# A change to a kernel

A Trainium2 kernel in raw Bass. Each change is traced through the code before it is run; then its result is given, and at the end why.

## The inputs

From the reference program:

~~~python
D_MODEL = 1024
BATCH = 1
SEQ = 256
DEPTH = 2
N_MEM = 256
CONV_WIDTH = D_MODEL
CONV_KERNEL = 31
DIFF_HEADS = 8
DIFF_HEAD_DIM = D_MODEL // DIFF_HEADS // 2
ATTN_WIDTH = DIFF_HEADS * 2 * DIFF_HEAD_DIM
IN_COLS = 2 * CONV_WIDTH + 3 * ATTN_WIDTH + 2 * D_MODEL
Q_BLOCK = 128
ROPE_THETA = 10000.0
X_HEADS = 4
X_HEAD_DIM = D_MODEL // X_HEADS
N_GROUPS = 4
EXPERTS_PER_GROUP = 8
N_EXPERTS = N_GROUPS * EXPERTS_PER_GROUP
TOP_K = 2
EXPERT_FF = D_MODEL // 2
MOE_BLOCK = 128
RMS_EPS = 1e-6
LN_EPS = 1e-5
kernel_name = 'hybrid_conformer_diffattn_hmoe_encoder'
_drawn_inputs = setup_inputs
def setup_inputs(seed: int = 0) -> dict:
    key = jax.random.key(seed)
    ks = iter(jax.random.split(key, 40))
    def w(shape, fan_in):
        return jax.random.normal(next(ks), shape, jnp.float32) * (fan_in ** -0.5)
    def gain(shape):
        return 1.0 + 0.02 * jax.random.normal(next(ks), shape, jnp.float32)
    def small(shape, s):
        return s * jax.random.normal(next(ks), shape, jnp.float32)
    L, D = DEPTH, D_MODEL
    return {
        'x': jax.random.normal(next(ks), (BATCH, SEQ, D), jnp.float32),
        'mem': jax.random.normal(next(ks), (BATCH, N_MEM, D), jnp.float32),
        'positions': jnp.broadcast_to(jnp.arange(SEQ, dtype=jnp.int32), (BATCH, SEQ)),
        'norm_mix_g': gain((L, D)),
        'w_in': w((L, D, IN_COLS), D),
        'conv_dw': w((L, CONV_KERNEL, CONV_WIDTH), CONV_KERNEL),
        'conv_db': small((L, CONV_WIDTH), 0.02),
        'conv_ln_g': gain((L, CONV_WIDTH)),
        'conv_ln_b': small((L, CONV_WIDTH), 0.02),
        'w_conv_out': w((L, CONV_WIDTH, D), CONV_WIDTH),
        'lam_q1': small((L, DIFF_HEAD_DIM), 0.1),
        'lam_k1': small((L, DIFF_HEAD_DIM), 0.1),
        'lam_q2': small((L, DIFF_HEAD_DIM), 0.1),
        'lam_k2': small((L, DIFF_HEAD_DIM), 0.1),
        'subln_g': gain((L, 2 * DIFF_HEAD_DIM)),
        'w_attn_out': w((L, ATTN_WIDTH, D), ATTN_WIDTH),
        'w_out': w((L, D, D), D),
        'norm_mem_g': gain((L, D)),
        'norm_x_g': gain((L, D)),
        'w_xq': w((L, D, D), D),
        'w_xkv': w((L, D, 2 * D), D),
        'w_xo': w((L, D, D), D),
        'norm_ffn_g': gain((L, D)),
        'w_group': w((L, D, N_GROUPS), D),
        'b_group': small((L, N_GROUPS), 0.01),
        'w_router': w((L, D, N_EXPERTS), D),
        'b_router': small((L, N_EXPERTS), 0.01),
        'w1': w((L, N_EXPERTS, D, EXPERT_FF), D),
        'w3': w((L, N_EXPERTS, D, EXPERT_FF), D),
        'w2': w((L, N_EXPERTS, EXPERT_FF, D), EXPERT_FF),
        'final_norm_g': gain((D,)),
    }
def setup_inputs(seed=0):
    import zlib
    import numpy as np
    out = dict(_drawn_inputs(seed))
    spreads = {}
    factors = {'norm_x_g': 5.616, 'b_group': 3.303, 'final_norm_g': 2.925}
    for name, (base, spread) in spreads.items():
        noise = np.random.default_rng([zlib.crc32(name.encode()), seed]).standard_normal(out[name].shape)
        drawn = base * np.exp(spread * noise) if base else spread * noise
        out[name] = __import__('jax').numpy.asarray(drawn.astype(out[name].dtype))
    for name, factor in factors.items():
        out[name] = (out[name] * factor).astype(out[name].dtype)
    return out
~~~

## The kernel

This version passes the check below. Parts that the changes do not touch are left out, as marked.

~~~python
import math
from contextlib import ExitStack
import numpy as np
import concourse.bass as bass
from concourse import mybir
P = 128
F32 = mybir.dt.float32
F32R = mybir.dt.float32r
I32 = mybir.dt.int32
ALU = mybir.AluOpType
ACT = mybir.ActivationFunctionType
AX = mybir.AxisListType
LAYERS = 2
T = 256
TT = T // P
D = 1024
DC = D // P
# ... lines 18 to 22 left out
GROUPS = 4
PER_GROUP = 8
EXPERTS = GROUPS * PER_GROUP
FF = D // 2
FC = FF // P
SLAB = 512
RING = 6
PAIRS = EXPERTS // 2
CAP = 32
MAX_PASSES = T // CAP
HALVES = D // SLAB
R_LNG, R_LNB, R_MIX, R_MEM, R_X, R_FFN = range(6)
ROWS = 6
NR = GROUPS + EXPERTS
K_WR = DC * ROWS
K_RB = K_WR + DC * NR
K_SUB = K_RB + NR
K_LAM = K_SUB + 1
K_XG = K_LAM + 1
NPK = K_XG + DC
# ... lines 43 to 46 left out
C_IOTA = C_MEAN + P
# ... lines 48 to 66 left out
SLABS = ["xk0", "a0", "g0", "a1", "g1", "q0", "q1", "k0", "k1", "v0", "v1", "gc0", "gc1", "ga0", "ga1",
         "xk1", "ao0", "ao1", "co0", "co1", "wo0", "wo1", "xv0", "xv1", "xq0", "xq1", "xo0", "xo1"]
# ... lines 69 to 76 left out
BANKS = 8
# ... lines 78 to 80 left out
EARLY_JOBS = (["xk.0", "xk.1"] + pairs("nm") + pairs("wf") + ["a.0", "a.1", "g.0", "g.1", "a.2", "a.3", "g.2", "g.3"]
              + pairs("f.0") + ["q.0"] + pairs("f.1") + ["q.1", "q.2", "y.0", "y.1", "q.3", "y.2", "y.3", "k.0", "k.1", "k.2"]
              + pairs("ct") + ["k.3"] + pairs("v."))
JOBS = list(EARLY_JOBS)
for _j in range(ATTN_STEPS // 2):
# ... lines 86 to 92 stand in the diff
        banks = (0, 1, 2, 3, 4, 6, 7) if job in EARLY_JOBS else (0, 1) if job.startswith("gate") else (0, 1, 2, 3)
        b = min(banks, key=lambda x: at[x])
        at[b] = n
        used[b] += 1
# ... lines 97 to 103 stand in the diff
        for j in range(4):
            at[f"{kind}.{j}"] = QUARTERS * SLABS.index(f"{kind}{j // 2}") + (1, 3)[j % 2]
    for kind in ("a", "g", "v", "xv", "wo", "xo"):
        for j in range(4):
            at[f"{kind}.{j}"] = QUARTERS * SLABS.index(f"{kind}{j // 2}") + 3
# ... lines 109 to 112 left out
def bank(job):
    return WHERE[job][0]
def turn(job):
    return WHERE[job][1]
# ... lines 117 to 121 left out
class Chain:
# ... lines 123 to 128 left out
    def after(self, n):
        self.eng.wait_ge(self.sem, n)
    def link(self, ins):
        self.after(self.note(ins))
# ... lines 133 to 171 left out
def encoder(nc, consts, x, mem, positions, norm_mix_g, w_in, conv_dw, conv_db, conv_ln_g, conv_ln_b, w_conv_out,
# ... lines 173 to 175 left out
    with ExitStack() as ctx:
# ... lines 177 to 183 left out
        uT = sb("uT", [P, DC, T])
# ... lines 185 to 192 left out
        small = sb("small", [P, 224])
        npass_i = sb("npass_i", [P, 1], I32)
        ps = ctx.enter_context(nc.psum_tensor("ps", [P, 8, SLAB], F32))
# ... lines 196 to 205 left out
        u_s = o_s = m_s = x_s = xo_s = (xsplit[:, 2], xsplit[:, 3])
# ... lines 207 to 230 left out
        uN = rows(6)
# ... lines 232 to 236 left out
        iota = cst[:, C_IOTA:C_IOTA + CAP]
        par = cur[:, 0:K_WR].rearrange("p (c r) -> p c r", c=DC)
        wr = cur[:, K_WR:K_RB].rearrange("p (c n) -> p c n", c=DC)
# ... lines 240 to 242 left out
        expert_gain = cur[:, K_XG:NPK]
# ... lines 244 to 260 left out
        nmx = small[:, 0:32].rearrange("p (s c) -> p s c", s=ATTN_STEPS)
        sm = small[:, 32:64].rearrange("p (s c) -> p s c", s=ATTN_STEPS)
        ssq = small[:, 66:82]
        ss = small[:, 82:84]
        xnm = small[:, 84:92].rearrange("p (s c) -> p s c", s=XHEADS)
        xsm = small[:, 92:100].rearrange("p (s c) -> p s c", s=XHEADS)
        cnt1 = small[:, 100:101]
        thr7 = small[:, 101:108]
        mss = small[:, 112:114]
# ... lines 270 to 275 stand in the diff
        def rt(*shape):
            n = int(np.prod(shape))
            a = rbuf[:, roff[0]:roff[0] + n]
# ... lines 279 to 284 left out
        logit = rt(TT, NR)
# ... lines 286 to 303 left out
        tok_w = rt(TT, EXPERTS)
        tok_w2 = rt(TT, EXPERTS)
        picked = rt(TT, EXPERTS)
        rank = rt(TT, EXPERTS)
        roff[0] = 0
        rbuf = big[:, 3, :]
        sel = rt(TT, 2, CAP)
        spread = rt(TT, 2, 2, CAP)
        xe = rt(DC, 2 * CAP)
        up_t = rt(FC, 2, CAP)
        rbuf = big[:, 4, :]
        roff[0] = 0
        y_sb = rt(SLAB)
        scat = rt(2, T)
        up_sb = rt(SLAB)
        silu_t = rt(FC, 2, CAP)
# ... lines 320 to 336 left out
        sel_ready, spread_ready, xg_done, gt_done, xe_ready, scat_ready, up_half, up_done, up_out, upt_done, silu_ready, \
            upt_ready, y_done, y_out, added = (sem("moe_" + n) for n in (
                "select_ready", "spread_ready", "gathered", "spread_turned", "tokens_ready", "scatter_ready",
                "up_first_half", "up_done", "up_out", "up_turned", "silu_ready", "hidden_ready", "down_done", "down_out", "added"))
        fin_g, fin_ss, fin_var, fin_sq, fin_ch, fin_out, out_done = (sem("final_" + n) for n in (
            "gain_in", "squares", "variance", "root", "chain", "rows_ready", "stored"))
# ... lines 343 to 347 left out
        unread = [sum(WHERE[j][0] == b for j in UNFREED) for b in range(BANKS)]
        full = [layered(USED[b], f"bank_full_{b}") for b in range(BANKS)]
        free = [layered(USED[b] - unread[b], f"bank_free_{b}") for b in range(BANKS)]
        dch, ach = sem("vector_chain"), sem("scalar_chain")
        cur_ready = layered(2, "layer_params_ready")
        ups_used = layered(2, "layer_up_halves_used")
        w_hi, w_lo, w_used = (layered(NQ, "weights_" + n) for n in ("high", "low", "used"))
        hi_ready, lo_ready = layered(2 * DC + 4, "operand_high_ready"), layered(2 * DC + 4, "operand_low_ready")
# ... lines 356 to 362 stand in the diff
        ln_var, ln_root, ln_y = layered(1, "ln_variance"), layered(1, "ln_root"), layered(TT, "ln_scaled")
        qraw_ready, rope_full, rope_ready = (layered(8, n) for n in ("rope_raw_ready", "rope_turned", "rope_ready"))
# ... lines 365 to 370 left out
        o_var, o_root, o_norm = (layered(1, "subln_" + n) for n in ("variance", "root", "ready"))
        xk_ready, xv_ready, merged_ready, xq_ready = (layered(4, n) for n in (
            "xk_ready", "xv_ready", "merged_ready", "xq_ready"))
        h_ready = layered(8, "h_ready")
# ... lines 375 to 382 left out
        def slab_source(name, L):
            kind, half = name[:-1], int(name[-1])
# ... lines 385 to 411 left out
        def _(sp):
# ... lines 413 to 443 left out
            for L in range(LAYERS):
# ... lines 445 to 462 left out
                passes = sp.value_load(npass_i[0:1, 0:1], min_val=1, max_val=MAX_PASSES)
# ... lines 464 to 469 left out
            for s in range(TT):
                sp.wait_ge(fin_out, s + 1)
                sp.dma_start(out[0, s * P:(s + 1) * P, :], uN[:, s, :]).then_inc(out_done, 16)
            sp.wait_ge(out_done, 16 * TT)
        @block.gpsimd
        def _(pool):
# ... lines 476 to 485 left out
            for i in range(LAYERS):
                src = memT[:].rearrange("p c t -> p (c t)") if i == 0 else big[:, 1 + i, :]
                pool.dma_start(mem_t_dram[(i - 1) % LAYERS], src).then_inc(st_msto, 16)
# ... lines 489 to 521 left out
        def _(act):
# ... lines 523 to 525 left out
            for row, s in ((R_LNG, conv_ln_g), (R_LNB, conv_ln_b), (R_MIX, norm_mix_g), (R_MEM, norm_mem_g),
                           (R_X, norm_x_g), (R_FFN, norm_ffn_g)):
                act.dma_start(prow[row:row + 1], s.rearrange("(o l) d -> o l d", o=1)).then_inc(par_in, 16)
# ... lines 529 to 535 left out
            for s in range(TT):
                act.activation(uT[:, s * FC:(s + 1) * FC, :].rearrange("p c t -> p (c t)"), memN[:, s, :], ACT.Square,
                               accum_out=mss[:, s:s + 1]).then_inc(st_mss, 1)
# ... lines 539 to 543 left out
            act.activation(small[:, 108:112], small[:, 104:108], ACT.Exp).then_inc(st_exp, 1)
            u = act.alloc_register("act_unit")
            act.reg_mov(u, 0)
            def evac(job, dst, func=ACT.Copy, scale=1.0):
                b = bank(job)
                act.wait_ge(*due(full[b], turn(job)))
                src = ps[:, b, :]
                if len(dst.shape) == 3:
                    src = src.rearrange("p (c t) -> p c t", c=2)
                return act.activation(dst, src, func, scale=scale)
            act.wait_ge(x_in, 16)
            for L in range(LAYERS):
# ... lines 556 to 568 left out
                def squares(n):
                    for s in range(TT):
                        if n > 0:
                            act.wait_ge(*due(h_ready, 4 * (n - 1) + 3 + s))
                        act.activation(uN[:, s, :], h[:, s, :], ACT.Square,
                                       accum_out=ss[:, s:s + 1]).then_inc(n_ss, 1)
                    root(n)
                def root(n):
                    act.wait_ge(*due(n_var, n + 1))
                    act.activation(ss, ss, ACT.Sqrt).then_inc(n_root, 1)
                def scale_rows(n, tiles):
                    act.wait_ge(*due(n_inv, n + 1))
# ... lines 581 to 588 stand in the diff
                            ins = act.activation(dst[:, 2 * j + c, :], ps[:, b, c * T:(c + 1) * T], ACT.Copy,
                                                 scale=par[:, 2 * j + c, row:row + 1])
                            if c == 0:
                                ins.then_inc(n_turned, 1)
                            else:
                                ins.then_inc(free[b], 1)
                def turned_high(kind, dst, row):
                    for j in range(4):
                        b = bank(f"{kind}{j}")
                        act.wait_ge(*due(full[b], turn(f"{kind}{j}")))
                        for c in range(2):
                            act.activation(dst[0][:, 2 * j + c, :], ps[:, b, c * T:(c + 1) * T], ACT.Copy,
                                           scale=par[:, 2 * j + c, row:row + 1]).then_inc(hi_ready, 1)
                def out(job, dst, ready, n, func=ACT.Copy, scale=1.0):
# ... lines 603 to 606 left out
                    act.sem_inc(free[bank(job)], 1)
# ... lines 608 to 615 left out
                else:
                    act.wait_ge(added, act.snap(u))
                    act.activation(uN[:, 1, :], h_sum(1), ACT.Square, accum_out=ss[:, 1:2]).then_inc(n_ss, 1)
                    act.wait_ge(row_taken, L)
                    act.activation(uN[:, 0, :], h[:, 0, :], ACT.Square, accum_out=ss[:, 0:1]).then_inc(n_ss, 1)
# ... lines 621 to 628 left out
                act.wait_ge(*due(cur_ready, 1))
                turned_high("nm", u_s, R_MIX)
                for j in range(4):
                    ahead(f"wf{j}")
                    b = bank(f"wf{j}")
                    act.wait_ge(*due(full[b], turn(f"wf{j}")))
# ... lines 635 to 637 left out
                    act.sem_inc(free[b], 1)
# ... lines 639 to 642 left out
                def y_out(half):
                    for b in range(TT):
                        out(f"y.{2 * half + b}", y_conv[:, b, half * SLAB:(half + 1) * SLAB], conv_y, 2 * half + b + 1)
                def silu_columns():
                    for j in range(4):
                        b = bank(f"ct{j}")
                        act.wait_ge(*due(full[b], turn(f"ct{j}")))
                        for c in range(2):
# ... lines 651 to 655 left out
                            else:
                                ins.then_inc(free[b], 1)
# ... lines 658 to 702 left out
                for j in range(4):
                    act.wait_ge(*due(full[bank(f"oT{j}")], turn(f"oT{j}")))
# ... lines 705 to 712 left out
                for j in range(4):
                    act.wait_ge(*due(free[bank(f"ct{j}")], turn(f"ct{j}")))
# ... lines 715 to 723 left out
                def xexp(hd):
                    act.wait_ge(*due(xnm_ready, hd + 1))
                    for s in range(TT):
                        act.activation(E[:, hd % 2, s, :], ps[:, 4 + hd % 2, s * T:(s + 1) * T], ACT.Exp,
                                       bias=xnm[:, hd, s:s + 1], accum_out=xsm[:, hd, s:s + 1]).then_inc(xexp_ready, 1)
# ... lines 729 to 742 left out
                xexp(2)
                xturn(1)
                xexp(3)
# ... lines 746 to 753 stand in the diff
                                   h[:, s, :].rearrange("t (k p c) -> t k p c", k=2, c=DC // 2), ACT.Copy,
                                   scale=ss[:, s:s + 1]).then_inc(n_ready_act, 1)
                act.wait_ge(*due(r_diff, 1))
# ... lines 757 to 760 left out
                passes = act.value_load(npass_i[0:1, 0:1], min_val=1, max_val=MAX_PASSES)
                def pair():
                    n = act.snap(u)
# ... lines 764 to 768 left out
                    act.activation(up_sb.rearrange("t (c p) -> t p c", c=FC), ps[:, 1, :].rearrange("t (p c) -> t p c", c=FC),
                                   ACT.Copy).then_inc(up_out, 1)
                    act.wait_ge(upt_done, n + 1)
                    a4 = ps[:, 2, :].rearrange("p (f e w s) -> p f e w s", f=FC, e=2, w=2)
                    act.activation(silu_t, a4[:, :, :, 0, :], ACT.Silu).then_inc(silu_ready, 1)
                    act.reg_add(u, u, 1)
# ... lines 775 to 787 left out
            act.wait_ge(added, act.snap(u))
            for s in range(TT):
                act.activation(uT[:, s * FC:(s + 1) * FC, :].rearrange("p c t -> p (c t)"), h_sum(s), ACT.Square,
                               accum_out=ss[:, s:s + 1]).then_inc(fin_ss, 1)
            act.wait_ge(fin_var, 1)
            act.activation(ss, ss, ACT.Sqrt).then_inc(fin_sq, 1)
        @block.vector
        def _(dve):
# ... lines 796 to 815 left out
            dve.tensor_scalar(mss, mss, 1.0 / D, RMS_EPS, ALU.mult, ALU.add).then_inc(st_mvar, 1)
# ... lines 817 to 828 left out
            dve.tensor_reduce(small[:, 104:108], lp, AX.X, ALU.add).then_inc(st_dot, 1)
# ... lines 830 to 840 left out
            for j in range(4):
                for i in range(LAYERS):
                    gain = pk[:, i, 0:K_WR].rearrange("p (c r) -> p c r", c=DC)[:, 2 * j:2 * j + 2, R_MEM]
                    dst = memT if i == 0 else chunks(1 + i)
                    ins = dve.tensor_tensor(dst[:, 2 * j:2 * j + 2, :],
                                            ps[:, j, :].rearrange("p (c t) -> p c t", c=2),
                                            gain.unsqueeze(2).to_broadcast([P, 2, T]), ALU.mult)
# ... lines 848 to 851 left out
            for L in range(LAYERS):
# ... lines 853 to 860 left out
                def low_ahead(job):
                    low_to(LAST_QUARTER[job] + SPLITS)
                def both(job):
                    return ps[:, bank(job), :].rearrange("p (c t) -> p c t", c=2)
# ... lines 865 to 871 stand in the diff
                    dve.reciprocal(ss, ss).then_inc(n_inv, 1)
                    dve.wait_ge(*due(n_inv, n + 1))
                def norm(n):
# ... lines 875 to 882 stand in the diff
                                          ALU.mult).then_inc(free[bank(job)], 1)
                def low(job, dst, c, n, have, scale, ready):
# ... lines 885 to 889 left out
                def turned_low(kind, dst, row, n):
                    for c in range(DC):
                        low(f"{kind}{c // 2}", dst, c, 1, (hi_ready, n + 2 * (c // 2) + 2), par[:, c, row:row + 1], lo_ready)
                        if c % 2:
                            dve.wait_ge(*due(lo_ready, n + c + 1))
                            dve.sem_inc(free[bank(f"{kind}{c // 2}")], 1)
# ... lines 896 to 900 left out
                if L > 0:
                    dve.wait_ge(added, dve.snap(u))
                    dve.tensor_copy(h[:, 0, :], h_sum(0)).then_inc(row_taken, 1)
                    dve.wait_ge(row_taken, L)
                dve.tensor_copy(cur[:, 0:K_WR], pk[:, L, 0:K_WR]).then_inc(cur_ready, 1)
                dve.wait_ge(*due(cur_ready, 1))
# ... lines 907 to 911 left out
                def gated(j):
                    job, s, half = f"a.{j}", j % 2, j // 2
                    low_ahead(f"g.{j}")
                    dve.wait_ge(*due(sig_ready, j + 1))
                    dve.wait_ge(*due(full[bank(job)], turn(job)))
# ... lines 917 to 919 left out
                    dve.sem_inc(free[bank(job)], 1)
                def products(half):
                    for b in range(TT):
                        for r in range(2):
                            job = f"f.{half}{2 * b + r}"
                            dve.wait_ge(*due(full[bank(job)], turn(job)))
# ... lines 926 to 928 left out
                            dve.tensor_tensor(prods[r][0:PROD, b, cols], ps[0:PROD, bank(job), :], taps_f[0:PROD, r, cols],
                                              ALU.mult).then_inc(free[bank(job)], 1)
                def row_stats():
# ... lines 932 to 939 left out
                    dve.tensor_scalar(ln_rs, ln_mv[:, :, 1], LN_EPS, None, ALU.add).then_inc(ln_var, 1)
# ... lines 941 to 954 left out
                dve.tensor_copy(cur[:, K_WR:NPK], pk[:, L, K_WR:NPK]).then_inc(cur_ready, 1)
                dve.wait_ge(*due(cur_ready, 2))
# ... lines 957 to 959 left out
                for j in range(8):
# ... lines 961 to 970 left out
                    dve.tensor_tensor(dst, rt1, rt2, ALU.add).then_inc(rope_ready, 1)
# ... lines 972 to 985 left out
                for s in range(ATTN_STEPS):
# ... lines 987 to 998 left out
                    dve.scalar_tensor_tensor(amix[:, s % 2, :], E[:, s % 2, 0, :], rc[:, 0:1], etmp, ALU.mult,
                                             ALU.add).then_inc(a_ready, 1)
                    if s % 2 == 1:
                        job = f"gate.{s // 2}"
                        g, j = ((gate_c, s // 2) if s < 8 else (gate_a, s // 2 - 4))
                        dve.wait_ge(*due(full[bank(job)], turn(job)))
                        dve.tensor_copy(g[:, 2 * j:2 * j + 2, :], both(job)).then_inc(gate_raw, 1)
                        dve.wait_ge(*due(gate_raw, s // 2 + 1))
                        dve.sem_inc(free[bank(job)], 1)
# ... lines 1008 to 1011 left out
                dve.tensor_scalar(ssq, ssq, 1.0 / P, LN_EPS, ALU.mult, ALU.add).then_inc(o_var, 1)
# ... lines 1013 to 1018 left out
                for j in range(4):
                    low(f"oT{j}", o_s, 2 * j, 2, (hi_ready, DC + j + 1), sub_col, lo_ready)
                    dve.wait_ge(*due(lo_ready, DC + j + 1))
                    dve.sem_inc(free[bank(f"oT{j}")], 1)
# ... lines 1023 to 1028 left out
                for j in range(4):
                    job = f"ao.{j}"
                    low_ahead(job)
                    dve.wait_ge(*due(full[bank(job)], turn(job)))
                    mg[j] = ch.note(dve.tensor_tensor(merged[:, 2 * j:2 * j + 2, :], both(job),
                                                      gate_a[:, 2 * j:2 * j + 2, :], ALU.mult))
                    ch.after(mg[j])
                    dve.sem_inc(free[bank(job)], 1)
                for j in range(4):
                    job = f"co.{j}"
                    low_ahead(job)
                    dve.wait_ge(*due(full[bank(job)], turn(job)))
                    g = gate_c[:, 2 * j:2 * j + 2, :]
                    ch.link(dve.tensor_tensor(g, both(job), g, ALU.mult))
                    dve.sem_inc(free[bank(job)], 1)
                    m = merged[:, 2 * j:2 * j + 2, :]
                    hi, lo = (d[:, 2 * j:2 * j + 2, :] for d in m_s)
                    dve.tensor_tensor(hi, m, g, ALU.add).then_inc(m_hi, 1)
# ... lines 1047 to 1054 stand in the diff
                        hs = h[:, s, half * SLAB:(half + 1) * SLAB]
                        dve.tensor_tensor(hs, hs, ps[:, bank(job), :], ALU.add).then_inc(h_ready, 1)
                        dve.wait_ge(*due(h_ready, base + j + 1))
                        dve.sem_inc(free[bank(job)], 1)
                dve.wait_ge(*due(merged_ready, 4))
                dve.sem_inc(ahead_free, 1)
                add_to_h("wo.", 0)
                norm(1)
                low_ahead("xv.0")
                turned_low("nx", x_s, R_X, DC + 4)
                low_ahead("xv.2")
                for j in range(3):
                    low_ahead(f"xq.{j}")
                def xmax(hd):
                    dve.wait_ge(*due(xs_full, hd + 1))
                    dve.tensor_reduce(xnm[:, hd, :], ps[:, 4 + hd % 2, :].rearrange("p (s k) -> p s k", s=TT), AX.X,
# ... lines 1071 to 1077 left out
                def px_out(hd):
                    job = f"px{hd}"
                    dve.wait_ge(*due(full[bank(job)], turn(job)))
                    hi, lo = (d[:, 2 * hd:2 * hd + 2, :] for d in xo_s)
# ... lines 1082 to 1085 left out
                    dve.sem_inc(free[bank(job)], 1)
                xmax(0)
                xscale(0)
                low_ahead("xq.3")
                low_to(QUARTERS * (len(SLABS) - 1))
                for hd in range(1, XHEADS):
                    xmax(hd)
                    xscale(hd)
                    if hd >= 2:
# ... lines 1095 to 1111 stand in the diff
                dve.tensor_tensor(d_g, lg, over(m_g, GROUPS), ALU.subtract).then_inc(r_diff, 1)
                ch.link(dve.tensor_tensor(eq_g, lg, over(m_g, GROUPS), ALU.is_equal))
                ch.link(dve.tensor_tensor(eq_g, eq_g, desc(GROUPS), ALU.mult))
                ch.link(dve.tensor_reduce(mx_g, eq_g, AX.X, ALU.max))
                ch.link(dve.tensor_tensor(oh_g, eq_g, over(mx_g, GROUPS), ALU.is_equal))
                ch.link(dve.tensor_scalar(oh_g, oh_g, -1.0, 1e30, ALU.add, ALU.mult))
                for s in range(TT):
                    ch.link(dve.tensor_tensor(masked[:, s, :].rearrange("p (g e) -> p g e", g=GROUPS),
                                              logit[:, s, GROUPS:NR].rearrange("p (g e) -> p g e", g=GROUPS),
                                              oh_g[:, s, :].unsqueeze(2).to_broadcast([P, GROUPS, PER_GROUP]), ALU.add))
                for top, oh in ((top1, oh1), (top2, oh2)):
                    ch.link(dve.tensor_reduce(top, masked, AX.X, ALU.max))
                    ch.link(dve.tensor_tensor(first, masked, over(top, EXPERTS), ALU.is_equal))
                    ch.link(dve.tensor_tensor(first, first, desc(EXPERTS), ALU.mult))
                    ch.link(dve.tensor_reduce(mx_e, first, AX.X, ALU.max))
                    ch.link(dve.tensor_tensor(oh, first, over(mx_e, EXPERTS), ALU.is_equal))
                    if oh is oh1:
                        ch.link(dve.scalar_tensor_tensor(masked, oh1, -3e30, masked, ALU.mult, ALU.add))
                dve.tensor_tensor(gap, top2, top1, ALU.subtract).then_inc(r_gap, 1)
                dve.tensor_tensor(picked, oh1, oh2, ALU.add).then_inc(r_mask, 1)
                dve.wait_ge(*due(r_exp, 1))
                ch.link(dve.tensor_reduce(g_w, e_g, AX.X, ALU.add))
                ch.link(dve.reciprocal(g_w, g_w))
                dve.wait_ge(*due(r_gexp, 1))
                ch.link(dve.tensor_scalar(w_1, e_gap, 1.0, None, ALU.add))
# ... lines 1137 to 1139 left out
                ch.link(dve.tensor_tensor(tok_w, oh1, over(w_1, EXPERTS), ALU.mult))
                ch.link(dve.tensor_tensor(tok_w2, oh2, over(w_2, EXPERTS), ALU.mult))
                ch.link(dve.tensor_tensor(tok_w, tok_w, tok_w2, ALU.add))
                rkb = ps[:, bank("rank"), :]
                dve.wait_ge(*due(full[bank("rank")], turn("rank")))
                ch.link(dve.tensor_scalar(rank, rkb[:, 0:TT * EXPERTS].rearrange("p (s e) -> p s e", s=TT), float(D), 1.0,
# ... lines 1146 to 1151 stand in the diff
                                          cnt1.to_broadcast([P, MAX_PASSES - 1]), ALU.is_lt))
                ch.link(dve.tensor_reduce(cnt1, thr7, AX.X, ALU.add))
# ... lines 1154 to 1184 stand in the diff
            dve.wait_ge(fin_sq, 1)
            fc.link(dve.reciprocal(ss, ss))
            dve.wait_ge(fin_g, 16)
            dve.wait_ge(added, dve.snap(u))
            for s in range(TT):
                dve.scalar_tensor_tensor(uN[:, s, :], h_sum(s), ss[:, s:s + 1],
                                         memT[:, 0:FC, :].rearrange("p c t -> p (c t)"), ALU.mult,
                                         ALU.mult).then_inc(fin_out, 1)
        @block.tensor
        def _(pe):
# ... lines 1195 to 1204 left out
            def turn_rows(dst, src, j):
# ... lines 1206 to 1217 left out
            for L in range(LAYERS):
                due = layer_counts(L)
                def begin(job):
                    if turn(job) > 1:
                        pe.wait_ge(*due(free[bank(job)], turn(job) - 1))
                    return ps[:, bank(job), :]
                owed = []
                def settle():
                    for job in owed:
                        pe.wait_ge(*due(full[bank(job)], turn(job)))
                        pe.sem_inc(w_used, 1)
                    owed.clear()
                def used(last, job, more=()):
                    if job is None:
                        last.then_inc(w_used, 1)
                    else:
                        last.then_inc(full[bank(job)], 1)
# ... lines 1235 to 1248 left out
                def col_jobs(kind, slab, jobs, xs, after=None, have=None):
                    q = QUARTERS * SLABS.index(slab)
                    for n, j in enumerate(jobs):
# ... lines 1252 to 1256 left out
                        if after:
                            after(j)
                def row_jobs(kind, slab, jobs, xs, after=None, have=None):
                    q0 = QUARTERS * SLABS.index(slab)
                    dst = [begin(f"{kind}{j}") for j in jobs]
                    for c in range(QUARTERS):
                        q = q0 + c
                        hi, lo = split_quarter(q, 0), split_quarter(q, 1)
                        pe.wait_ge(*due(w_hi, q + 1))
                        if have is not None:
                            pe.wait_ge(*due(have[0], have[1] + (c + 1) * have[2]))
                        for s in range(TT):
                            for k in range(2):
                                xh, xl = (d[:, 2 * c + k, s * P:(s + 1) * P] for d in xs)
                                pe.matmul(dst[s], xh, hi[:, k, :], start=(c == 0 and k == 0), stop=False)
                                pe.matmul(dst[s], xl, hi[:, k, :], start=False, stop=False)
                        settle()
                        pe.wait_ge(*due(w_lo, q + 1))
                        for s in range(TT):
                            for k in range(2):
                                last = pe.matmul(dst[s], xs[0][:, 2 * c + k, s * P:(s + 1) * P], lo[:, k, :],
                                                 start=False, stop=(c == QUARTERS - 1 and k == 1))
# ... lines 1279 to 1288 stand in the diff
                settle()
                pe.wait_ge(*due(n_ready, 1))
                pe.wait_ge(*due(n_ready_act, 1))
                turn_norm("nm", uN)
                def taps_transform():
                    pe.wait_ge(taps_landed, L * 48 + 48)
                    for r in range(2):
                        for half in range(HALVES):
                            job = f"wf{2 * r + half}"
                            dst = begin(job)
                            pe.matmul(dst[0:PROD, :], taps_m[:, r * PROD:(r + 1) * PROD],
                                      taps_in[:, half * SLAB:(half + 1) * SLAB], start=True,
                                      stop=True).then_inc(full[bank(job)], 1)
                def forward(half):
                    for b in range(TT):
                        for r in range(2):
                            job = f"f.{half}{2 * b + r}"
                            dst = begin(job)
                            pe.wait_ge(*due(glu_ready, 2 * half + 2))
                            for s in range(TT):
                                last = pe.matmul(dst[0:PROD, :], fwd[b][s][:, r * PROD:(r + 1) * PROD],
                                                 glu[:, s, half * SLAB:(half + 1) * SLAB], start=(s == 0), stop=(s == TT - 1))
                            last.then_inc(full[bank(job)], 1)
                def backward(half):
                    for b in range(TT):
                        job = f"y.{2 * half + b}"
                        dst = begin(job)
                        for r in range(2):
                            pe.wait_ge(*due(free[bank(f"f.{half}{2 * b + r}")], turn(f"f.{half}{2 * b + r}")))
                            last = pe.matmul(dst, inv[r], prods[r][0:PROD + 1 - r, b, half * SLAB:(half + 1) * SLAB],
                                             start=(r == 0), stop=(r == 1))
                        last.then_inc(full[bank(job)], 1)
                def turn_conv():
                    pe.wait_ge(*due(ln_y, TT))
                    for j in range(4):
                        turn_rows(begin(f"ct{j}"), y_conv, j).then_inc(full[bank(f"ct{j}")], 1)
# ... lines 1325 to 1327 left out
                row_jobs("a.", "a1", (2, 3), u_s)
                row_jobs("g.", "g1", (2, 3), u_s)
                forward(0)
                def rotate(j):
                    pe.wait_ge(*due(qraw_ready, j + 1))
                    if j >= 1:
                        pe.wait_ge(*due(rope_ready, j))
                    pe.matmul(ps[:, ROPE_BANK, :], rot, qraw[:, j % 2].rearrange("p c t -> p (c t)"), start=True,
                              stop=True).then_inc(rope_full, 1)
                def after_q(j):
                    if j == 0:
                        forward(1)
                    else:
                        rotate(j - 1)
                    if j >= 2:
                        backward(j - 2)
                def after_k(j):
                    rotate(j + 3)
                    if j == 2:
                        turn_conv()
                col_jobs("q.", "q0", (0, 1), u_s, after_q)
# ... lines 1349 to 1355 stand in the diff
                    hd, t = s // TT, s % TT
                    if s >= 2:
# ... lines 1358 to 1403 left out
                for j in range(4):
# ... lines 1405 to 1409 left out
                    last.then_inc(full[bank(f"oT{j}")], 1)
# ... lines 1411 to 1445 left out
                def xvalues(hd):
# ... lines 1447 to 1454 left out
                    last.then_inc(full[bank(f"px{hd}")], 1)
                col_jobs("xq.", "xq0", (0, 1), x_s, have=(lo_ready, DC + 4, 1))
                def xq_job(j):
                    dst = begin(f"xq.{j}")
# ... lines 1459 to 1467 left out
                for hd in range(2, XHEADS + 2):
                    if hd < XHEADS:
                        xscores(hd)
                    if hd - 1 < XHEADS:
# ... lines 1472 to 1493 stand in the diff
                                  start=True, stop=True)
                pe.wait_ge(*due(r_mask, 1))
                dst = ps[:, bank("rank"), :]
# ... lines 1497 to 1500 left out
                pe.matmul(dst[:, 2 * EXPERTS:3 * EXPERTS], mean_m, picked[:, 1, :], start=False,
                          stop=True).then_inc(full[bank("rank")], 1)
                def pair(first=False):
                    n = pe.snap(u)
                    pe.wait_ge(sel_ready, n + 1)
                    for c in range(DC):
                        for s in range(TT):
                            last = pe.matmul(ps[:, 0, c * 2 * CAP:(c + 1) * 2 * CAP], uN[:, s, c * P:(c + 1) * P],
                                             sel[:, s].rearrange("p e s -> p (e s)"), start=(s == 0), stop=(s == TT - 1))
                    last.then_inc(xg_done, 1)
                    pe.wait_ge(spread_ready, n * 2 + 2)
                    for s in range(TT):
                        last = pe.transpose(ps[:, 2, s * P:(s + 1) * P],
                                            spread[:, s].rearrange("p e w s -> p (e w s)"), ident)
                    last.then_inc(gt_done, 1)
                    pe.wait_ge(xe_ready, n + 1)
# ... lines 1517 to 1544 left out
                    pe.wait_ge(upt_ready, n + 1)
                    for e in range(2):
                        pe.wait_ge(down_in[e], n * 16 + 16)
                    for f in range(FC):
                        for j in range(4):
                            e, half = j // 2, j % 2
# ... lines 1551 to 1554 left out
                    last.then_inc(y_done, 1)
                    pe.wait_ge(y_done, n + 1)
                    pe.sem_inc(freed[1], 2)
                    pe.wait_ge(y_out, n + 1)
# ... lines 1559 to 1569 left out
                passes = pe.value_load(npass_i[0:1, 0:1], min_val=1, max_val=MAX_PASSES)
# ... lines 1571 to 1592 left out
~~~

## The check

Each version is built for the chip and then run in the instruction-level simulator with its race detector on. The run must end, and the outputs must be finite and agree with the reference within bounds. A version can fail by a data race, a semaphore race, a deadlock, NaN or inf, wrong values, a read of memory that it has not written, or a refusal by the build. The simulator fills memory that was never written with NaN and refuses most reads of bytes that still belong to an earlier tile.

## Change 1, to the kernel above

~~~diff
--- before.py
+++ after.py
@@ -86,7 +86,7 @@
     JOBS += [f"gate.{_j}"]
 JOBS += ["xk.2"] + pairs("oT") + ["xk.3"] + pairs("ao.") + pairs("co.") + pairs("wo.")
 JOBS += ["xv.0", "xv.1"] + pairs("nx") + ["xv.2", "xv.3"] + pairs("xq.") + pairs("px") + pairs("xo.") + pairs("nf")
-JOBS += ["router", "rank"]
+JOBS += ["router0", "router1", "rank"]
 def banks_of_jobs():
     where, used, at = {}, [0] * BANKS, [-1] * BANKS
     for n, job in enumerate(JOBS):
@@ -97,7 +97,7 @@
         where[job] = (b, used[b])
     return where, used
 WHERE, USED = banks_of_jobs()
-UNFREED = ("router", "rank")
+UNFREED = ("router0", "router1", "rank")
 def last_quarters():
     at = {}
     for kind in ("q", "k", "xk", "ao", "co", "xq"):
@@ -270,6 +270,7 @@
         ln_stats = small[:, 120:144].rearrange("p (s h w) -> p s h w", s=TT, h=HALVES)
         ln_mv = small[:, 144:148].rearrange("p (s w) -> p s w", s=TT)
         ln_rs = small[:, 148:150]
+        half_ss = small[:, 152:156].rearrange("p (s h) -> p s h", s=TT)
         ahead_buf = [[big[:, b, :].rearrange("p (c n) -> p c n", c=DC // 2) for b in half] for half in ((0, 5), (1, 2))]
         rbuf = work
         roff = [0]
@@ -356,7 +357,7 @@
         mem_hi, mem_lo, m_hi, xo_hi = (layered(4, n) for n in ("memory_high", "memory_low", "merged_high", "cross_high"))
         conv_hi_ready, conv_lo_ready = (layered(1, n) for n in ("conv_high_ready", "conv_low_ready"))
         n_ss, n_var, n_root, n_inv, n_ready, n_turned, n_ready_act = (layered(c, "norm_" + n) for c, n in (
-            (3 * TT, "squares"), (3, "variance"), (3, "root"), (3, "root_inverse"), (2, "first_rows_ready"),
+            (4 * TT, "squares"), (3, "variance"), (3, "root"), (3, "root_inverse"), (2, "first_rows_ready"),
             (2, "columns_ready"), (2 + TT, "other_rows_ready")))
         sig_ready, glu_ready, taps_ready, conv_y, ln_out = (layered(4, n) for n in (
             "glu_sigmoid_ready", "glu_ready", "conv_taps_transformed", "conv_rows_ready", "ln_silu_ready"))
@@ -581,8 +582,12 @@
                     for s in tiles:
                         act.activation(uN[:, s, :], h[:, s, :], ACT.Copy,
                                        scale=ss[:, s:s + 1]).then_inc(n_ready_act, 1)
-                def turned(kind, dst, row):
-                    for j in (1, 3):
+                def half_squares(half):
+                    for s in range(TT):
+                        act.wait_ge(*due(h_ready, 4 + 2 * half + s + 1))
+                        act.activation(uN[:, s, half * SLAB:(half + 1) * SLAB], h[:, s, half * SLAB:(half + 1) * SLAB], ACT.Square,
+                                       accum_out=half_ss[:, s, half:half + 1]).then_inc(n_ss, 1)
+                def turned(kind, dst, row, j):
                         b = bank(f"{kind}{j}")
                         act.wait_ge(*due(full[b], turn(f"{kind}{j}")))
                         for c in range(2):
@@ -746,8 +751,11 @@
                 xturn(2)
                 xturn(3)
                 split_to(NQ)
-                squares(2)
-                turned("nf", uT, R_FFN)
+                half_squares(0)
+                turned("nf", uT, R_FFN, 1)
+                half_squares(1)
+                turned("nf", uT, R_FFN, 3)
+                root(2)
                 act.wait_ge(*due(n_inv, 3))
                 for s in range(TT):
                     act.activation(uN[:, s, :].rearrange("t (k c p) -> t k p c", k=2, c=DC // 2),
@@ -865,7 +873,9 @@
                 def bcast(job, n, row):
                     return par[:, n:n + 2, row].unsqueeze(2).to_broadcast([P, 2, T])
                 def variance(n):
-                    dve.wait_ge(*due(n_ss, TT * (n + 1)))
+                    dve.wait_ge(*due(n_ss, TT * (n + 1) if n < 2 else 4 * TT))
+                    if n == 2:
+                        ch.link(dve.tensor_reduce(ss, half_ss, AX.X, ALU.add))
                     dve.tensor_scalar(ss, ss, 1.0 / D, RMS_EPS, ALU.mult, ALU.add).then_inc(n_var, 1)
                 def inverse(n):
                     dve.wait_ge(*due(n_root, n + 1))
@@ -875,8 +885,7 @@
                     variance(n)
                     inverse(n)
                     dve.tensor_scalar(uN[:, 0, :], h[:, 0, :], ss[:, 0:1], None, ALU.mult).then_inc(n_ready, 1)
-                def turned(kind, dst, row):
-                    for j in (0, 2):
+                def turned(kind, dst, row, j):
                         job = f"{kind}{j}"
                         dve.wait_ge(*due(full[bank(job)], turn(job)))
                         dve.tensor_tensor(dst[:, 2 * j:2 * j + 2, :], both(job), bcast(job, 2 * j, row),
@@ -1047,8 +1056,8 @@
                     ch.link(dve.tensor_tensor(m, m, g, ALU.add))
                     dve.wait_ge(*due(m_hi, j + 1))
                     dve.tensor_tensor(lo, m, hi.bitcast(F32), ALU.subtract).then_inc(merged_ready, 1)
-                def add_to_h(kind, base):
-                    for j in range(4):
+                def add_to_h(kind, base, jobs=range(4)):
+                    for j in jobs:
                         job, s, half = f"{kind}{j}", j % 2, j // 2
                         low_ahead(job)
                         dve.wait_ge(*due(full[bank(job)], turn(job)))
@@ -1095,17 +1104,21 @@
                         px_out(hd - 2)
                 px_out(2)
                 px_out(3)
-                add_to_h("xo.", 4)
+                add_to_h("xo.", 4, (0, 1))
+                low_ahead("xo.2")
+                turned("nf", uT, R_FFN, 0)
+                add_to_h("xo.", 4, (2, 3))
+                turned("nf", uT, R_FFN, 2)
                 variance(2)
-                turned("nf", uT, R_FFN)
                 inverse(2)
                 def over(a, n):
                     return a.unsqueeze(2).to_broadcast([P, TT, n])
                 def desc(n):
                     return cst[:, C_DESC + EXPERTS - n:C_DESC + EXPERTS].unsqueeze(1).to_broadcast([P, TT, n])
-                dve.wait_ge(*due(full[bank("router")], turn("router")))
                 for s in range(TT):
-                    ch.link(dve.scalar_tensor_tensor(logit[:, s, :], ps[:, bank("router"), s * NR:(s + 1) * NR],
+                    dve.wait_ge(*due(full[bank(f"router{s}")], turn(f"router{s}")))
+                for s in range(TT):
+                    ch.link(dve.scalar_tensor_tensor(logit[:, s, :], ps[:, bank(f"router{s}"), 0:NR],
                                                      ss[:, s:s + 1], rb, ALU.mult, ALU.add))
                 lg = logit[:, :, 0:GROUPS]
                 ch.link(dve.tensor_reduce(m_g, lg, AX.X, ALU.max))
@@ -1146,6 +1159,29 @@
                                           ALU.mult, ALU.add))
                 ch.link(dve.tensor_tensor(rank, rank, picked, ALU.mult))
                 ch.link(dve.tensor_scalar(rank, rank, -1.0, None, ALU.add))
+                def two(tokens, i):
+                    return tokens[:, :, 2 * i:2 * i + 2] if isinstance(i, int) else tokens[:, :, bass.ds(i * 2, 2)]
+                def pair_head(n, i):
+                    dve.tensor_tensor(sel, two(rank, i).unsqueeze(3).to_broadcast([P, TT, 2, CAP]),
+                                      iota.unsqueeze(1).unsqueeze(1).to_broadcast([P, TT, 2, CAP]),
+                                      ALU.is_equal).then_inc(sel_ready, 1)
+                    dve.wait_ge(sel_ready, n + 1)
+                    for dup in range(2):
+                        dve.tensor_tensor(spread[:, :, :, dup, :], sel,
+                                          two(tok_w, i).unsqueeze(3).to_broadcast([P, TT, 2, CAP]),
+                                          ALU.mult).then_inc(spread_ready, 1)
+                def pair_tail(n):
+                    dve.wait_ge(xg_done, n + 1)
+                    dve.tensor_tensor(xe, ps[:, 0, :].rearrange("p (c s) -> p c s", c=DC),
+                                      expert_gain.unsqueeze(2).to_broadcast([P, DC, 2 * CAP]),
+                                      ALU.mult).then_inc(xe_ready, 1)
+                    dve.wait_ge(silu_ready, n + 1)
+                    a4 = ps[:, 2, :].rearrange("p (f e w s) -> p f e w s", f=FC, e=2, w=2)
+                    dve.tensor_tensor(up_t, silu_t, a4[:, :, :, 1, :], ALU.mult).then_inc(upt_ready, 1)
+                    dve.wait_ge(y_done, n + 1)
+                    dve.tensor_copy(y_sb, ps[:, 3, :]).then_inc(y_out, 1)
+                    dve.reg_add(u, u, 1)
+                pair_head(dve.snap(u), 0)
                 ch.link(dve.tensor_reduce(cnt1, rkb[:, TT * EXPERTS:(TT + 1) * EXPERTS], AX.X, ALU.max))
                 ch.link(dve.tensor_scalar(cnt1, cnt1, float(D), None, ALU.mult))
                 ch.link(dve.tensor_tensor(thr7, cst[:, C_THR:C_THR + MAX_PASSES - 1],
@@ -1154,31 +1190,23 @@
                 dve.tensor_scalar(npass_i[:], cnt1, 1.0, None, ALU.add).then_inc(rank_ready, 1)
                 dve.wait_ge(*due(rank_ready, 1))
                 dve.sem_inc(np_ready, 1)
+                pair_tail(dve.snap(u))
+                with dve.Fori(1, PAIRS) as i:
+                    n = dve.snap(u)
+                    pair_head(n, i)
+                    pair_tail(n)
                 passes = dve.value_load(npass_i[0:1, 0:1], min_val=1, max_val=MAX_PASSES)
-                with dve.Fori(0, passes) as _p:
-                    with dve.Fori(0, PAIRS) as i:
-                        n = dve.snap(u)
-                        dve.tensor_tensor(sel, rank[:, :, bass.ds(i * 2, 2)].unsqueeze(3).to_broadcast([P, TT, 2, CAP]),
-                                          iota.unsqueeze(1).unsqueeze(1).to_broadcast([P, TT, 2, CAP]),
-                                          ALU.is_equal).then_inc(sel_ready, 1)
-                        dve.wait_ge(sel_ready, n + 1)
-                        for dup in range(2):
-                            dve.tensor_tensor(spread[:, :, :, dup, :], sel,
-                                              tok_w[:, :, bass.ds(i * 2, 2)].unsqueeze(3).to_broadcast([P, TT, 2, CAP]),
-                                              ALU.mult).then_inc(spread_ready, 1)
-                        dve.wait_ge(xg_done, n + 1)
-                        dve.tensor_tensor(xe, ps[:, 0, :].rearrange("p (c s) -> p c s", c=DC),
-                                          expert_gain.unsqueeze(2).to_broadcast([P, DC, 2 * CAP]),
-                                          ALU.mult).then_inc(xe_ready, 1)
-                        dve.wait_ge(silu_ready, n + 1)
-                        a4 = ps[:, 2, :].rearrange("p (f e w s) -> p f e w s", f=FC, e=2, w=2)
-                        dve.tensor_tensor(up_t, silu_t, a4[:, :, :, 1, :], ALU.mult).then_inc(upt_ready, 1)
-                        dve.wait_ge(y_done, n + 1)
-                        dve.tensor_copy(y_sb, ps[:, 3, :]).then_inc(y_out, 1)
-                        dve.reg_add(u, u, 1)
-                    dve.drain()
-                    dve.tensor_scalar(rank, rank, -float(CAP), None, ALU.add)
-                    dve.drain()
+                with dve.If(passes > 1):
+                    with dve.Fori(1, passes) as _p:
+                        dve.drain()
+                        dve.tensor_scalar(rank, rank, -float(CAP), None, ALU.add)
+                        dve.drain()
+                        with dve.Fori(0, PAIRS) as i:
+                            n = dve.snap(u)
+                            pair_head(n, i)
+                            pair_tail(n)
+                    dve.nop()
+                dve.nop()
             fc = Chain(dve, fin_ch)
             dve.wait_ge(fin_ss, TT)
             dve.tensor_scalar(ss, ss, 1.0 / D, RMS_EPS, ALU.mult, ALU.add).then_inc(fin_var, 1)
@@ -1279,10 +1307,10 @@
                             if c == QUARTERS - 1 and s < TT - 1:
                                 last.then_inc(full[bank(f"{kind}{jobs[s]}")], 1)
                         used(last, f"{kind}{jobs[-1]}" if c == QUARTERS - 1 else None)
-                        if after and c == 0:
-                            after()
-                def turn_norm(kind, src):
-                    for j in range(4):
+                        if after:
+                            after(c)
+                def turn_norm(kind, src, jobs=range(4)):
+                    for j in jobs:
                         job = f"{kind}{j}"
                         turn_rows(begin(job), src, j).then_inc(full[bank(job)], 1)
                 col_jobs("xk.", "xk0", (0, 1), mem_s, have=(mem_lo, 0, 2))
@@ -1349,7 +1377,7 @@
                 col_jobs("q.", "q1", (2, 3), u_s, after_q)
                 col_jobs("k.", "k0", (0, 1), u_s, after_k)
                 col_jobs("k.", "k1", (2, 3), u_s, after_k)
-                row_jobs("v.", "v0", (0, 1), u_s, lambda: rotate(7))
+                row_jobs("v.", "v0", (0, 1), u_s, lambda c: rotate(7) if c == 0 else None)
                 row_jobs("v.", "v1", (2, 3), u_s)
                 settle()
                 def scores(s):
@@ -1472,22 +1500,31 @@
                         xturn(hd - 1)
                     xvalues(hd - 2)
                 row_jobs("xo.", "xo0", (0, 1), xo_s, have=(xo_ready, 0, 1))
-                row_jobs("xo.", "xo1", (2, 3), xo_s)
+                def route(ks):
+                    for s in range(TT):
+                        dst = begin(f"router{s}")
+                        for k in ks:
+                            if s == 0 and k % 2 == 0:
+                                pe.wait_ge(*due(free[bank(f"nf{k // 2}")], turn(f"nf{k // 2}")))
+                                if k % 4 == 2:
+                                    pe.wait_ge(*due(n_turned, k // 4 + 1))
+                            last = pe.matmul(dst[:, 0:NR], uT[:, k, s * P:(s + 1) * P], wr[:, k, :],
+                                             start=(k == 0), stop=(k == DC - 1))
+                        if ks[-1] == DC - 1:
+                            last.then_inc(full[bank(f"router{s}")], 1)
+                def route_first_half(c):
+                    if c == 0:
+                        pe.wait_ge(*due(h_ready, 6))
+                        turn_norm("nf", h, (0, 1))
+                    if c == 2:
+                        pe.wait_ge(*due(cur_ready, 2))
+                        route(range(DC // 2))
+                row_jobs("xo.", "xo1", (2, 3), xo_s, route_first_half)
                 settle()
                 pe.sem_inc(freed[1], LATE_STEPS)
                 pe.wait_ge(*due(h_ready, 8))
-                turn_norm("nf", h)
-                pe.wait_ge(*due(cur_ready, 2))
-                dst = begin("router")
-                for s in range(TT):
-                    for k in range(DC):
-                        if s == 0 and k % 2 == 0:
-                            pe.wait_ge(*due(free[bank(f"nf{k // 2}")], turn(f"nf{k // 2}")))
-                            if k % 4 == 2:
-                                pe.wait_ge(*due(n_turned, k // 4 + 1))
-                        last = pe.matmul(dst[:, s * NR:(s + 1) * NR], uT[:, k, s * P:(s + 1) * P], wr[:, k, :],
-                                         start=(k == 0), stop=(k == DC - 1))
-                last.then_inc(full[bank("router")], 1)
+                turn_norm("nf", h, (2, 3))
+                route(range(DC // 2, DC))
                 for s in range(TT):
                     for half in range(HALVES):
                         pe.matmul(ps[:, 4 + 2 * s + half, :], ident, h[:, s, half * SLAB:(half + 1) * SLAB],
~~~

### Trace

1. The hunks in order.
- JOBS and UNFREED: `router` becomes `router0`, `router1`, so every later job moves one place.
- `half_ss`: `small[:, 152:156]`.
- `n_ss` layer count goes from 6 to 8.
- Scalar: `half_squares`, and `turned` per `j`. The order is halves 0 and 1 interleaved with nf1 and nf3, then `root(2)`.
- Vector `variance(2)`: waits for 8 and reduces `half_ss` into `ss`. `turned` is per `j`; `add_to_h` takes a job subset; xo and nf are interleaved.
- Logits are read from two banks.
- `pair_head`/`pair_tail`: the first head is issued before the `cnt1` work. The first pair is peeled, and later passes go under `If`.
- Tensor: `after(c)` is called in every quarter, `turn_norm` takes subsets, and `route` is split in two around the last quarter of xo1.

2. Bank numbers, run by hand. EARLY_JOBS counts xk 2, nm 4, wf 4, a/g 8, f.0 4, q.0 1, f.1 4, the ten from q.1 to k.2, ct 4, k.3 1 and v. 4, which is 46. Four names per `pairs` fits every use (`wf{2*r+half}`, `f.{half}{2*b+r}`, `ct{j}`). `min(banks, key=at)` cycles through 0,1,2,3,4,6,7. Job 45 falls on 45 mod 7 = 3, so jobs 42 to 45 sit in banks 0,1,2,3. The gates use only (0,1): eight gates (`s < 8` and `s // 2 - 4` give 16 steps), so gate.0 takes bank 0, gate.6 bank 0 and gate.7 bank 1. The late jobs then cycle 2,3,0,1.

3. Late jobs numbered from 1: xk.2 is 1, oT 2-5, xk.3 6, ao 7-10, co 11-14, wo 15-18, xv.0/1 19-20, nx 21-24, xv.2/3 25-26, xq 27-30, px 31-34, xo 35-38, nf 39-42. Job 35 has (35-1) mod 4 = 2, giving bank 0. So xo.0-3 are in 0,1,2,3, and nf0-3 likewise. router0 is 0, router1 is 1, and rank (job 45) is bank 2. Before the change rank was job 44, in bank 1.

4. Can the early router groups harm xo.2 and xo.3, which are still open? Those are banks 2 and 3; the routers are 0 and 1. A `start=True` clears only its own bank's bits (the Trainium skill, PSUM page). Router0's later `k=4` matmul finds its bits set, because nothing else starts in bank 0 between the halves. nf0 and nf1 were both freed before: `begin` waits on `free`, and the second call of `begin` merely repeats the wait. Harmless.

5. Does the new ordering stall? Tensor at c=0 of xo1 waits `h_ready` 6. Vector reaches it after xo.0 and xo.1, whose `full` come from the finished xo0. `turn_norm("nf", h, (0, 1))` needs banks 0 and 1 freed by those same adds. At c=2 `route` waits for free of nf0 (Vector `turned(...,0)`, issued before the wait for xo.2) and nf1 (Scalar, after `half_squares(0)`, which needs h_ready 5 and 6). Neither needs xo.2. The last of the low splits for xo1 is issued by `low_ahead("xo.2")` before the turn, and Scalar has done `split_to(NQ)` earlier. With 4 split buffers, NQ-1 needs only quarter NQ-5, in xo0. nf2 then waits for xo.2 to be freed by `add_to_h(..., (2, 3))`. No cycle appears.

6. `h` under concurrent use: nf0 and nf1 cover chunks 0-3, columns 0-511, and `half_squares(0)` reads the same half. Vector meanwhile adds to columns 512-1023. `half_squares(1)` waits 7 and 8. These are disjoint. The `route` counts: k=2 wants n_turned 1 and free of nf1; k=4 wants free of nf2; k=6 wants n_turned 2 and free of nf3. All `uT` chunks are ready when used. Whether an unseen alias still holds `uT` or `small[:, 152:156]` lies in left-out lines.

7. Norm counts: squares(0) and (1) give 4, and the halves give 4 more, reaching 8 = `4 * TT`. The [P,2,2] reduction along X gives [P,2]; `ch.link` waits before the in-place scaling. `root(2)` waits n_var 3. Scalar's scaled write of `uN` follows n_inv 3, which follows all eight squares. The half sums are all written before the reduction.

8. Loop totals: Vector runs one peeled pair, 15 more, then (passes-1)×16, which is 16×passes as before. The rank subtraction precedes each later pass, between drains. `u` advances once per pair. The counts agree.

9. The moved head. The new order on Vector is: `rank` computed from bank 2 columns 0-63 and linked; then `pair_head(dve.snap(u), 0)`; then `ch.link(dve.tensor_reduce(cnt1, rkb[:, TT * EXPERTS:(TT + 1) * EXPERTS], AX.X, ALU.max))`. The last reads bank 2, columns 64-95. In the old order this read was linked and finished before any `sel_ready` of the layer. What does the head release? After `sel_ready` n+1 Tensor fills bank 0 with 16 matmuls. After `spread_ready` 2n+2 it issues `pe.transpose(ps[:, 2, s * P:(s + 1) * P], ...)` for s = 0, 1, that is, bank 2, columns 0-255.

10. Is the `cnt1` read before those transposes? `spread_ready` comes from the two instructions ahead of the reduction, so it covers neither its start nor its finish. `xe_ready`, the first signal after the count work, is waited on by Tensor only after the transposes. The 16 gather matmuls give a delay, not an order. Once the second spread completes, the reduction and the transposes may run together on one bank in all four quadrants. The columns overlap too, so the maximum could come from spread data. The PSUM page calls a TensorE write against a VectorE read of one bank and quadrant a collision, needing a semaphore.

11. Could an earlier Tensor wait on `np_ready` close it? The printed `pair` body up to the transpose waits only on `sel_ready` and `spread_ready`. Its `value_load` stands after the definition, and `pair(first=False)` suggests a first pair issued ahead of it. The call site and any Tensor wait for the count are in left-out lines, so this part is not certain. If the count were awaited first, the pair would be ordered after the read.

12. Other banks in the peeled pair: bank 0 held router0, whose logits were read and linked before `rank`. Bank 1 is written by the up products, after `xe_ready`, and bank 3 later still. Only bank 2 is exposed, and it became rank's bank through the inserted job.

13. Weighing: router accumulation, norm counts, waits and pass totals hold. The one fault found is the unordered read of `rkb` in bank 2 against the first pair's transposes, met in layer 0. The race detector would report it before any value is compared. The forecast is a data race, with the remaining doubt on the unseen placement of Tensor's count wait.

Verdict before the run: it fails with a data race (chance of passing: 22 in 100).

### Result

The version failed with a data race.

~~~text
PsumBankConflict: PSUM bank conflict (core 0): PE WRITE(ps) and the earlier DVE READ(ps) both use PSUM bank 2, partitions 0-31, and nothing orders them: the earlier instruction is DVE instruction #414 and engine PE is only synchronized with DVE instructions through #413.
Prior Instruction I-3289 : DVE TensorReduce out=[dt.float32@small_set+100:[[224, 128], [1, 1]]] in=[dt.float32@ps_set+1088:[[4096, 128], [1, 32]]] op=AluOpType.max axis=AxisListType.X  update:S[vector_chain]++1
Current Instruction I-7460 :  PE Matmult wait:S[moe_spread_ready]>=R[PE_tmp_7457] out=[dt.float32@ps_set+1024:[[4096, 128], [1, 128]]] in=[dt.float32@cst_set:[[1806, 128], [1, 128]], dt.float32@big_set+6272:[[14336, 128], [1, 128]]] start_tensor_calc=True stop_tensor_calc=True is_transpose=True tile_size=(128, 128) tile_position=(0, 0) 
~~~

## Trying a fix

Steps 9 and 10 found this fault: DVE #414, the `cnt1` maximum over `rkb`, reads bank 2; PE's transpose waits only on `moe_spread_ready`, which reaches #413. The linked reduction must precede `pair_head`, so that its signals cover the read; the remaining count work can stay behind.

~~~diff
--- before.py
+++ after.py
@@ -1182,6 +1182,6 @@
                     dve.tensor_copy(y_sb, ps[:, 3, :]).then_inc(y_out, 1)
                     dve.reg_add(u, u, 1)
+                ch.link(dve.tensor_reduce(cnt1, rkb[:, TT * EXPERTS:(TT + 1) * EXPERTS], AX.X, ALU.max))
                 pair_head(dve.snap(u), 0)
-                ch.link(dve.tensor_reduce(cnt1, rkb[:, TT * EXPERTS:(TT + 1) * EXPERTS], AX.X, ALU.max))
                 ch.link(dve.tensor_scalar(cnt1, cnt1, float(D), None, ALU.mult))
                 ch.link(dve.tensor_tensor(thr7, cst[:, C_THR:C_THR + MAX_PASSES - 1],
~~~

`ch.link` waits for the reduction before Vector issues `sel`, so both head signals follow the last read of `rkb` and Tensor's transposes are ordered. Later count work touches only `small`, `cst` and `npass_i`. No semaphore count or storage changes, and Vector waits on nothing new from Tensor. The remaining risk is a fault in the peeled tail, the `If` or the second layer, which the first stop hid. Chance of passing: 82 in 100.

The patched version passed the check.

The pass confirms that ordering the linked reduction before the head cures the fault; the patched version was not run on a chip. It gives up one overlap: the reduction no longer runs behind the first pair's gather. The threshold and `npass_i` work still follows the head. The run shows no further fault that the check catches, but the other hunks were not tested alone. No printed line needs the same mend.

## Why change 1 failed

The deciding rule is the Trainium skill's PSUM page: a TensorE write and a VectorE read of one bank and quadrant need a semaphore. In the original kernel the linked count read preceded the loop that signalled `sel_ready`, so the head's own signals covered it.

On a chip, overlap would raise `PSUM_COLLISION` and could corrupt the count maximum, and with it the pass count. Not run on a chip.

The trace in hindsight. The verdict was right, by the reported cause: steps 3, 9 and 10 decided it.

Step 10 is false in calling `xe_ready` "the first signal after the count work". `sem_inc(np_ready, 1)` comes earlier; `xe_ready` is only the first that the printed `pair` body awaits. The finding stands, since step 11 takes up `np_ready`.

Step 11 rested on left-out lines. The message settles its doubt: Tensor had no order past the second spread, so no count wait came before the transpose. Step 6 left possible aliases of `uT` and `small[:, 152:156]` open; the patched version's pass shows none that the check catches.

To carry over. When the first trip of a loop is issued ahead of work that used to precede the loop, list the PSUM banks that work still reads or writes. For each one, check that another engine's first access to the same bank and quadrant is ordered by semaphores, directly or through other instructions, after that work's access has completed, recomputing the bank if the job list changed.
